# A change to a kernel

A Trainium2 kernel in raw Bass. Each change is traced through the code before it is run; then its result is given, and at the end why.

## The inputs

From the reference program:

~~~python
D_MODEL = 1024
BATCH = 1
SEQ = 256
DEPTH = 2
GRID_W = 64
CTX_LEN = 256
HEAD_DIM = 64
MIX_WIDTH = 1024
N_MOD = 9
FFN_HIDDEN = 2816
NORM_EPS = 1e-6
FOURIER_GROUPS = 4
FOURIER_WIDTH = FOURIER_GROUPS * HEAD_DIM
GLA_HEADS = 6
GLA_DK = 64
GLA_DV = 128
GLA_GATE_RANK = 16
GLA_TAU = 16.0
GLA_CHUNK = 64
CONV_GROUPS = 4
CONV_WIDTH = CONV_GROUPS * HEAD_DIM
CONV_TAPS = 3
DIFF_HEADS = 6
DIFF_DV = 2 * HEAD_DIM
Q_BLOCK = 128
ROPE_THETA = 10000.0
ROPE_AXIS_DIM = HEAD_DIM // 2
N_EVEN = (DEPTH + 1) // 2
N_ODD = DEPTH // 2
EVEN_SPLITS = (FOURIER_WIDTH, GLA_HEADS * GLA_DK, GLA_HEADS * GLA_DK, GLA_HEADS * GLA_DV, GLA_HEADS * GLA_DV, GLA_GATE_RANK, GLA_GATE_RANK)
EVEN_IN = sum(EVEN_SPLITS)
ODD_SPLITS = (CONV_WIDTH, CONV_WIDTH, CONV_WIDTH, DIFF_HEADS * 2 * HEAD_DIM, DIFF_HEADS * 2 * HEAD_DIM, DIFF_HEADS * DIFF_DV)
ODD_IN = sum(ODD_SPLITS)
N_MIXERS = 2
RET_QK_DIM = 256
RET_HEADS = D_MODEL // RET_QK_DIM
RET_V_DIM = 2 * RET_QK_DIM
RET_CHUNK = 128
def setup_inputs(seed=0):
    out = dict(first_inputs(seed))
    for name, value in second_inputs(seed + 1).items():
        if name != "x":
            out[name + "_2"] = value
    return out
def setup_inputs(seed=0):
    import zlib
    import numpy as np
    out = dict(_drawn_inputs(seed))
    spreads = {}
    factors = {'ada_b': 2.928,
     'norm_ffn1': 4.454,
     'norm_ffn2': 4.954,
     'gla_gate_b': 6.765,
     'gla_norm': 5.666,
     'conv_b': 187.438,
     'lambda_q1': 8.0,
     'lambda_k1': 8.0,
     'lambda_q2': 3.47,
     'diff_norm': 25.463,
     'rel_bias_2': 5.267}
    for name, (base, spread) in spreads.items():
        noise = np.random.default_rng([zlib.crc32(name.encode()), seed]).standard_normal(out[name].shape)
        drawn = base * np.exp(spread * noise) if base else spread * noise
        out[name] = jnp.asarray(drawn.astype(out[name].dtype))
    for name, factor in factors.items():
        out[name] = (out[name] * factor).astype(out[name].dtype)
    return out
~~~

## The kernel

This version passes the check below. Parts that the changes do not touch are left out, as marked.

~~~python
import math
from contextlib import ExitStack
import numpy as np
import concourse.bass as bass
from concourse import mybir
P = 128
F32 = mybir.dt.float32
F32R = mybir.dt.float32r
ALU = mybir.AluOpType
ACT = mybir.ActivationFunctionType
AX = mybir.AxisListType.X
D = 1024
KC = D // P
T = 256
TB = T // P
FFN = 2816
FC = FFN // P
HALVES = ((0, 12), (12, 10))
EPS_RMS = 1e-6
EPS_LN = 1e-5
MODS = 9
GLA_HEADS, GLA_DK, GLA_DV, GLA_CHUNK, GLA_TAU = 6, 64, 128, 64, 16.0
NCH = 2 * T // GLA_CHUNK
DIFF_HEADS, HD = 6, 64
LAM_INIT = 0.8 - 0.6 * math.exp(-0.3)
RET_HEADS, RET_DK, RET_DV = 4, 256, 512
ATT_HEADS, ATT_GROUPS = 16, 3
DILATED = ((128, 1), (512, 4), (2048, 16))
NUM_BUCKETS, MAX_DISTANCE = 32, 2048
ALPHA = 4 ** 0.25
NEG = -1e30
SMALL = [("cond", 2 * KC), ("ada_b", 2 * MODS * KC), ("norm_ffn1", 2 * KC), ("norm_mix", 2 * KC),
# ... lines 33 to 35 left out
SMALL_AT = {}
# ... lines 37 to 40 left out
SMALL_N = _at
XN, MID, TEMPS, WORK = 0, 32768, 90496, 106880
UNIT = 2048
NRAW, NSPLIT = 4, 3
class Engine:
    def __init__(self, sem):
        self.sem, self.count, self.steps, self.first = sem, 0, [], []
    def do(self, op, *after, signal=True):
        waits = [t for t in (*self.first, *after) if t is not None]
        self.first = []
        self.steps.append([waits, op, signal])
        if signal:
            self.count += 1
            return (self.sem, self.count)
        return None
    def last(self):
        if not self.steps:
            return None
        if not self.steps[-1][2]:
            self.steps[-1][2] = True
            self.count += 1
        return (self.sem, self.count)
    def emit(self, eng):
        seen = {}
        for waits, op, signal in self.steps:
# ... lines 66 to 76 left out
    def __init__(self, tiles):
        self.tiles, self.order, self.readers = tiles, list(range(len(tiles))), [()] * len(tiles)
    def take(self):
        b = self.order.pop(0)
        return b, self.tiles[b], self.readers[b]
    def free(self, b, *readers):
        self.readers[b] = readers
        self.order.append(b)
class Unit:
    pass
class Recorder:
    def __init__(self, hi, lo, raw):
        self.plan, self.tiles = [], (hi, lo, raw)
    def take(self, w, k0, kn, c0, cn, split=True):
        self.plan.append((w, k0, kn, c0, cn, split))
        u = Unit()
        u.hi, u.lo, u.raw = (t[:, 0, 0:kn * cn].rearrange("p (k c) -> p k c", k=kn) for t in self.tiles)
        u.ready = ()
        return u
    def done(self, unit, token):
        pass
class Weights:
    def __init__(self, plan, hi, lo, raw, sync, sems, act, dve, pool):
        self.plan, self.hi, self.lo, self.raw = plan, hi, lo, raw
        self.sync, self.sems, self.act, self.dve, self.pool = sync, sems, act, dve, pool
        self.loaded = self.split = self.taken = 0
        self.raw_free = [()] * NRAW
        self.split_free = [()] * NSPLIT
        self.split_slot = 0
        self.units = []
    def load_tile(self):
# ... lines 108 to 112 left out
        u.raw = self.raw[:, slot, 0:kn * cn].rearrange("p (k c) -> p k c", k=kn)
        src = w[k0 * P:(k0 + kn) * P, c0:c0 + cn].rearrange("(k p) c -> p k c", p=P)
        self.sync.do(lambda e: e.dma_start(u.raw, src).then_inc(self.sems[slot], 16), *self.raw_free[slot], signal=False)
        u.loaded = (self.sems[slot], 16 * (i // NRAW + 1))
        u.ready = (u.loaded,)
        self.raw_free[slot] = None
# ... lines 119 to 124 left out
        raw, hi, lo = self.raw[:, u.slot, 0:n], self.hi[:, s, 0:n], self.lo[:, s, 0:n]
# ... lines 126 to 131 left out
        self.raw_free[u.slot] = (a, b)
# ... lines 133 to 151 left out
    def take(self, w, k0, kn, c0, cn, split=True):
        self.pump()
        u = self.units[self.taken]
        assert self.taken < self.split and self.plan[self.taken][1:] == (k0, kn, c0, cn, split)
        self.taken += 1
        return u
    def done(self, u, token):
        if u.is_split:
            self.split_free[u.split_slot] = (token,)
        else:
            self.raw_free[u.slot] = (token,)
        self.pump()
class Program:
    def __init__(self, nc, io, handles, engines, stream):
        self.nc, self.io, self.h = nc, io, handles
        self.pe, self.act_e, self.dve, self.pool, self.sync = engines
        self.w = stream
        self.banks = Banks(handles["psum"])
        self.ada_next = 0
        self.loads = 0
        self.mod_ready = {}
    def mm(self, out, lhsT, rhs, start, stop, *after, signal=False, loose=False):
        return self.pe.do(lambda e: e.matmul(out, lhsT, rhs, start=start, stop=stop,
                                             skip_group_check=loose), *after, signal=signal)
    def transpose(self, out, in_, *after, signal=False):
        ident = self.h["ident"]
        return self.pe.do(lambda e: e.transpose(out, in_, ident[:, :]), *after, signal=signal)
    def act(self, out, in_, func, *after, scale=1.0, bias=0.0, accum=None):
        if accum is None:
            return self.act_e.do(lambda e: e.activation(out, in_, func, bias=bias, scale=scale), *after)
        return self.act_e.do(lambda e: e.activation(out, in_, func, bias=bias, scale=scale,
                                                    accum_out=accum), *after)
    def tt(self, out, a, b, op, *after, eng=None):
        return (eng or self.dve).do(lambda e: e.tensor_tensor(out, a, b, op), *after)
    def ts(self, out, a, s1, s2, op0, op1, *after, eng=None):
        if s2 is None:
            return (eng or self.dve).do(lambda e: e.tensor_scalar(out, a, s1, None, op0), *after)
        return (eng or self.dve).do(lambda e: e.tensor_scalar(out, a, s1, s2, op0, op1), *after)
    def stt(self, out, a, s, b, op0, op1, *after):
        return self.dve.do(lambda e: e.scalar_tensor_tensor(out, a, s, b, op0, op1), *after)
    def scan(self, out, keep, a, *after):
        return self.dve.do(lambda e: e.tensor_tensor_scan(out, keep, a, 0.0, ALU.mult, ALU.add), *after)
    def recip(self, out, a, *after):
        return self.dve.do(lambda e: e.reciprocal(out, a), *after)
    def rmax(self, out, a, *after):
        return self.dve.do(lambda e: e.tensor_reduce(out, a, AX, ALU.max, negate=True), *after)
    def copy(self, out, a, *after):
        return self.dve.do(lambda e: e.tensor_copy(out, a), *after)
    def load(self, dst, src, *after):
        sem = self.h["load_sems"][self.loads]
        self.loads += 1
        self.sync.do(lambda e: e.dma_start(dst, src).then_inc(sem, 16), *after, signal=False)
        return (sem, 16)
    def place(self, name, at, shape, dtype=F32):
        key = (name, at)
        if key not in self.h["placed"]:
            self.h["placed"][key] = self.nc.alloc_sbuf_tensor_at(name, shape, dtype, offset=self.h["work"] + at)
        return self.h["placed"][key]
    def barrier(self):
        tokens = [e.last() for e in (self.pe, self.act_e, self.dve, self.pool)]
        for e in (self.pe, self.act_e, self.dve, self.pool):
            e.first = list(tokens)
        return tokens
    def small(self, name, a=0, b=None):
        s, e = SMALL_AT[name]
        return self.h["small"][:, s + a:(e if b is None else s + b)]
    def product3(self, out, a_hi, a_lo, b_hi, b_lo, start, stop, *after, signal=False):
        self.mm(out, a_hi, b_hi, start, False, *after)
        self.mm(out, a_hi, b_lo, False, False)
        return self.mm(out, a_lo, b_hi, False, stop, signal=signal)
    def project(self, u, c, x, n, bank, after, ks=range(KC), k0=0, start=True, stop=True, cols=0):
        ks = list(ks)
        for i, k in enumerate(ks):
            t = self.product3(bank[:, 0:n], u.hi[:, k - k0, c:c + P], u.lo[:, k - k0, c:c + P],
                              x.hi[:, k, cols:cols + n], x.lo[:, k, cols:cols + n],
                              start and i == 0, stop and i == len(ks) - 1,
                              *u.ready, *x.ready[k], *(after if i == 0 else ()), signal=i == len(ks) - 1)
        return t
    def project_first(self, units, x, n, **kw):
        jobs = [(u, c, *self.banks.take()) for u in units for c in (0, P)]
        for k in range(KC):
            out = []
            for u, c, b, bank, free in jobs:
                t = self.product3(bank[:, 0:n], u.hi[:, k, c:c + P], u.lo[:, k, c:c + P], x.hi[:, k, 0:n], x.lo[:, k, 0:n],
                                  k == 0, k == KC - 1, *u.ready, *x.ready[k], *free, signal=k == KC - 1)
                out.append((b, bank, t))
        return out
    def project_tiles(self, w, cols, x, n, between=lambda: None):
        for i in range(0, len(cols), 2):
            pair = cols[i:i + 2]
            if i == 0 and len(pair) == 2:
                us = [self.w.take(w, 0, KC, c, 256) for c in pair]
                done = self.project_first(us, x, n)
                for q, u in enumerate(us):
                    self.w.done(u, done[2 * q + 1][2])
                    yield done[2 * q:2 * q + 2]
                between()
            else:
                for c in pair:
                    u = self.w.take(w, 0, KC, c, 256)
                    done = []
                    for q in range(2):
                        b, bank, free = self.banks.take()
                        done.append((b, bank, self.project(u, q * P, x, n, bank, free)))
                    self.w.done(u, done[1][2])
                    yield done
                    between()
    def project_rows(self, u, cn, x, tb, bank, after):
        for k in range(KC):
            t = self.product3(bank[:, 0:cn], x.hi[:, k, tb * P:(tb + 1) * P], x.lo[:, k, tb * P:(tb + 1) * P],
                              u.hi[:, k, 0:cn], u.lo[:, k, 0:cn], k == 0, k == KC - 1,
                              *u.ready, *x.ready[k], *(after if k == 0 else ()), signal=k == KC - 1)
        return t
    def ada_step(self):
        if self.ada_next >= 2 * MODS * 4:
            self.ada_finish()
            return
        h = self.h
        i = self.ada_next
        self.ada_next += 1
        layer, c = divmod(i, MODS * 4)
        u = self.w.take(self.io["ada_w"][layer], 0, KC, c * 256, 256, split=False)
        b, bank, free = self.banks.take()
        for k in range(KC):
            g = k % 4
            t = self.mm(bank[32 * g:32 * g + 32, 0:256], h["cs"][:, k, :], u.raw[:, k, :], k < 4, k >= 4,
                        *u.ready, self.cs_ready, *free, signal=k >= 4)
        self.w.done(u, t)
        s = i % 2
        e = self.act(h["ada_rows"][:, s, :], bank[:, 0:256], ACT.Copy, t, *self.ada_free[s])
        self.banks.free(b, e)
        self.ada_finish()
        self.ada_open = (i, s, e, layer * MODS * KC + 2 * c)
# ... lines 285 to 290 left out
        b, bank, free = self.banks.take()
# ... lines 292 to 300 left out
    def ada_until(self, layer, part):
        last = (layer * MODS + part + 1) * 4
        while self.ada_next < last:
            self.ada_step()
        if last - 1 not in self.mod_ready:
            self.ada_finish()
        return self.mod_ready[last - 1]
    def mod(self, layer, part):
        at = (layer * MODS + part) * KC
        return self.h["mod"][:, at:at + KC, :]
    def square_sum(self, k, src, n, *after):
        h = self.h
        if k == 0:
            self.sum_tok = self.act(h["acc"][:, 0:n], src, ACT.Square, *after, *self.acc_free)
            return
        s = k % 2
        t = self.act(h["sq"][:, s, 0:n], src, ACT.Square, *after, *self.sq_free[s])
        self.sum_tok = self.tt(h["acc"][:, 0:n], h["acc"][:, 0:n], h["sq"][:, s, 0:n], ALU.add, t, self.sum_tok,
                               eng=self.pool)
        self.sq_free[s] = (self.sum_tok,)
# ... lines 321 to 337 left out
    def rms_rows(self, n, width, eps, sum_tok):
        h = self.h
        sb, stat, sfree = self.banks.take()
        for tb in range(n // P):
            t = self.mm(stat[:, tb:tb + 1], h["acc"][:, tb * P:(tb + 1) * P], h["ones"][:, 0:1], True, True,
                        sum_tok, *sfree, signal=True)
        self.acc_free = (t,)
        rb, rows, rfree = self.banks.take()
        read, toks = self.columns_to_rows(stat, t, n // P, width, eps, [(rows, tb * P, rfree) for tb in range(n // P)])
        self.banks.free(sb, read)
        return rb, rows, toks[-1]
# ... lines 349 to 354 left out
        rb, rows, rt = self.rms_rows(n, D, EPS_RMS, sum_tok)
# ... lines 356 to 374 left out
    def split_into(self, hi, lo, src, *after, free=()):
        a = self.act(hi, src, ACT.Copy, *after, *free)
        b = self.tt(lo, src, hi.bitcast(F32), ALU.subtract, a, *after, *free)
        return [a, b]
    def ffn(self, w_in, w_out, x, n, update, between=lambda: None, before_down=lambda half: None):
# ... lines 380 to 384 left out
        def gated(q, b, bank, t):
            gates[q] = self.act(h["sg"][:, q, 0:n], bank[:, 0:n], ACT.Silu, t, *self.sg_free[q])
            self.banks.free(b, gates[q])
# ... lines 388 to 427 left out
                    u = self.w.take(w_out, j0 + part * hk, hk, c * 256, 256)
                    ends = []
                    for q in range(2):
                        t = self.project(u, q * P, hid, n, pair[q][1], pair[q][2],
                                         ks=range(part * hk, part * hk + hk), k0=part * hk, start=part == 0, stop=part == 1)
                        ends.append(t)
                    self.w.done(u, t)
                for q in range(2):
                    d = update(2 * c + q, pair[q][1], ends[q], half)
                    self.banks.free(pair[q][0], d)
                between()
            hid_free = (t,)
    def gated_update(self, layer, part, factor, n, last_half=1):
        h = self.h
        hT = h["hT"]
        def gate():
            mt = self.ada_until(layer, part)
            self.gate_ready = self.ts(h["gate"][:, :, :], self.mod(layer, part), factor, None, ALU.mult, None, mt,
                                      *self.gate_free)
        def update(k, bank, ready, half):
            ends = []
            for c in range(n // T):
                cs = slice(c * T, (c + 1) * T)
                ends.append(self.stt(hT[:, k, cs], bank[:, cs], h["gate"][:, k, c:c + 1], hT[:, k, cs], ALU.mult, ALU.add,
                                     ready, self.gate_ready, *self.h_ready))
            self.gate_free = (ends[-1],)
            self.h_tok[k] = ends[-1]
            if half == last_half:
                self.square_sum(k, hT[:, k, 0:n], n, *ends)
            return ends[-1]
        return gate, update
    def mix_out(self, w_out, x, n, update, kn=KC):
# ... lines 460 to 478 left out
        self.x_free = (t,)
    def evac(self, dst, bank, t, eng="act", func=ACT.Copy, scale=1.0, *after):
        if eng == "act":
            return self.act(dst, bank, func, t, *after, scale=scale)
        return self.copy(dst, bank, t, *after)
    def even_mixer(self, x):
        h, io, n = self.h, self.io, 2 * T
        w = io["even_w_in"]
        q = self.place("gla_q", MID, [P, 3, n])
        k = self.place("gla_k", MID + 6144, [P, 3, n])
        v = self.place("gla_v", MID + 12288, [P, 4, 768])
        r = self.place("gla_r", MID + 24576, [P, 6, n])
        zf = self.place("gla_zf", MID + 36864, [P, 4, 256])
        zg = self.place("gla_zg", MID + 40960, [P, n])
        gw = self.place("gla_gw", MID + 43008, [P, 2, 384])
        fy = self.place("four_y", MID + 46080, [P, 2, n])
        bar = self.barrier()
        z = self.pool.do(lambda e: e.memset(gw[96:128, :, :], 0.0), *bar)
        gwt = [self.load(gw[96 + 16 * d:112 + 16 * d, d, :], io["gate_w"][d], z, *bar) for d in range(2)]
        qk = []
        for c, done in enumerate(self.project_tiles(w, [256, 512, 768], x, n, self.ada_step)):
            for j, (b, bank, t) in enumerate(done):
                m = 2 * c + j
                dst = q[:, m, :] if m < 3 else k[:, m - 3, :]
                e = self.act(dst, bank[:, :], ACT.Copy, t, scale=GLA_DK ** -0.5 if m < 3 else 1.0)
                self.banks.free(b, e)
                qk.append(e)
        u = self.w.take(w, 0, KC, 2592 - P, P)
        b, bank, free = self.banks.take()
        t = self.project(u, 0, x, n, bank, free)
        self.w.done(u, t)
        zgt = self.act(zg[96:128, :], bank[96:128, :], ACT.Copy, t)
        self.banks.free(b, zgt)
        def rows(c0, dst, c):
            u = self.w.take(w, 0, KC, c0, 256)
            ends = []
            for tb in range(4):
                b, bank, free = self.banks.take()
                t = self.project_rows(u, 256, x, tb, bank, free)
                e = self.copy(dst[:, tb, c:c + 256], bank[:, 0:256], t)
                self.banks.free(b, e)
                ends.append(e)
            self.w.done(u, t)
            self.ada_step()
            return ends
        zft = rows(0, zf, 0)
        vt = [e for c in range(3) for e in rows(1024 + 256 * c, v, 256 * c)]
        rt = []
# ... lines 527 to 537 left out
        bar = self.barrier()
# ... lines 539 to 607 left out
        def decays(m):
            for d, o in enumerate(dirs):
                w_ = o.sets[m % 2]
                line = o.ls[:, :] if d == 0 else o.ls[:, ::-1]
                o.t6 = self.scan(line, seg[:, :], line, o.t5, cseg)
                ends = by_chunk(o.ls[:, :])[:, :, 63:64] if d == 0 else by_chunk(o.ls[:, :])[:, :, 0:1]
                w_.dec_t = self.act(w_.dec[:, :], ends, ACT.Exp, o.t6, *w_.free, scale=inv)
                w_.e1 = self.act(w_.qd[:, :], o.ls[:, :], ACT.Exp, o.t6, *w_.free, scale=inv)
                w_.e2 = self.act(w_.kd[:, :], o.ls[:, :], ACT.Exp, o.t6, *w_.free, scale=-inv)
                o.d1 = self.tt(by_chunk(o.l[:, :]), ends.broadcast_to([P, NCH, GLA_CHUNK]), by_chunk(o.ls[:, :]),
                               ALU.subtract, o.t6, o.t5)
                w_.e3 = self.act(w_.ks[:, :], o.l[:, :], ACT.Exp, o.d1, *w_.free, scale=inv)
        def decayed(m):
            for o in dirs:
                w_ = o.sets[m % 2]
                w_.qd_t = self.tt(w_.qd[:, :], w_.qd[:, :], q[:, m, :], ALU.mult, w_.e1, *qk)
                w_.kd_t = self.tt(w_.kd[:, :], w_.kd[:, :], k[:, m, :], ALU.mult, w_.e2, *qk, eng=self.pool)
                w_.ks_t = self.tt(w_.ks[:, :], w_.ks[:, :], k[:, m, :], ALU.mult, w_.e3, *qk)
# ... lines 626 to 713 left out
        bar = self.barrier()
# ... lines 715 to 717 left out
        for hd in range(6):
# ... lines 719 to 721 left out
            if len(taken) == 6:
                break
        read, toks = self.columns_to_rows(sbank, t, 24, GLA_DV, EPS_RMS, outs)
        self.banks.free(sbank_b, read)
        for hd in range(6):
            y = self.stt(r[:, hd, :], r[:, hd, :], self.small("gla_norm"), taken[hd][1][:, :], ALU.mult, ALU.mult,
                         toks[4 * hd + 3])
            self.banks.free(taken[hd][0], y)
            self.x.ready.append(self.split_into(xh[:, 2 + hd, :], xl[:, 2 + hd, :], r[:, hd, :], y))
        return self.x
    def rope(self, dst, src, cos, sin, rot, n, *after):
        b, bank, free = self.banks.take()
        t = self.mm(bank[:, 0:n], rot, src, True, True, *after, *free, signal=True)
        s = self.rope_i % 2
        self.rope_i += 1
        h = self.h
        t1 = self.tt(h["rt"][:, s, 0:n], bank[:, 0:n], sin, ALU.mult, t, *self.rt_free[s])
        self.banks.free(b, t1)
        t2 = self.tt(dst, src, cos, ALU.mult, t, *after, eng=self.pool)
        t3 = self.tt(dst, dst, h["rt"][:, s, 0:n], ALU.add, t1, t2)
        self.rt_free[s] = (t3,)
        return t3
    def odd_mixer(self, x):
        h, io = self.h, self.io
        w = io["odd_w_in"]
        q = self.place("df_q", MID, [P, 6, T])
        k = self.place("df_k", MID + 6144, [P, 6, 2 * T])
        v = self.place("df_v", MID + 18432, [P, 4, 768])
        z3 = self.place("df_z", MID + 30720, [P, 3, 2, T])
        cs = self.place("df_cs", MID + 36864, [P, 2, T])
        rot = self.place("df_rot", MID + 38912, [P, P])
        raw = self.place("df_raw", MID + 39424, [P, 4, T])
        h["rt"] = self.place("df_rt", MID + 43520, [P, 2, T])
        self.rt_free = [(), ()]
        y = self.place("df_y", MID + 45568, [P, 8, T])
        bar = self.barrier()
        ccs = self.load(cs[:, :, :], io["axial"], *bar)
        crot = self.load(rot[:, :], io["axial_rot"], *bar)
        lam = self.small("lambdas")
        lv = h["lam"]
        t = self.tt(lv[0:64, 0:2], lam[0:64, 0:2], lam[0:64, 2:4], ALU.mult)
        b, bank, free = self.banks.take()
        t = self.mm(bank[:, 0:2], h["ones"][0:64, :], lv[0:64, 0:2], True, True, t, *free, signal=True)
        t = self.act(lv[:, 2:4], bank[:, 0:2], ACT.Exp, t)
        self.banks.free(b, t)
        t = self.tt(lv[:, 4:5], lv[:, 3:4], lv[:, 2:3], ALU.subtract, t)
        lam_t = self.ts(lv[:, 5:6], lv[:, 4:5], -LAM_INIT, None, ALU.add, None, t)
        zt = []
        for c, done in enumerate(self.project_tiles(w, [0, 256, 512], x, T, self.ada_step)):
            for j, (b, bank, t) in enumerate(done):
                e = self.act(z3[:, c, j, :], bank[:, 0:T], ACT.Copy, t)
                self.banks.free(b, e)
                zt.append(e)
        qt, kt = [], []
        raw_free = [()] * 4
        i = 0
        for part, dst, toks in ((0, q, qt), (1, k, kt)):
            for c in range(3):
                u = self.w.take(w, 0, KC, 768 + 768 * part + 256 * c, 256)
                for j in range(2):
                    m = 2 * c + j
                    n = T * (1 + part)
                    b, bank, free = self.banks.take()
                    t = self.project(u, j * P, x, n, bank, free)
                    s = i % 4
                    i += 1
                    e = self.act(raw[:, s, :], bank[:, 0:T], ACT.Copy, t, *raw_free[s])
                    if part:
                        e2 = self.act(k[:, m, T:2 * T], bank[:, T:2 * T], ACT.Copy, t)
                        toks.append(e2)
                        self.banks.free(b, e2)
                    else:
                        self.banks.free(b, e)
                    e = self.rope(dst[:, m, 0:T], raw[:, s, :], cs[:, 0, :], cs[:, 1, :], rot[:, :], T, e, ccs, crot)
                    raw_free[s] = (e,)
                    toks.append(e)
                self.w.done(u, t)
                self.ada_step()
        vt = []
        for c in range(3):
            u = self.w.take(w, 0, KC, 2304 + 256 * c, 256)
            for tb in range(4):
                b, bank, free = self.banks.take()
                t = self.project_rows(u, 256, x, tb, bank, free)
                e = self.copy(v[:, tb, 256 * c:256 * c + 256], bank[:, 0:256], t)
                self.banks.free(b, e)
                vt.append(e)
            self.w.done(u, t)
            self.ada_step()
        conv_y = []
        for j in range(2):
            u_ = z3[:, 1, j, :]
            tap = [self.small("conv_w", 2 * a + j, 2 * a + j + 1) for a in range(3)]
            t = self.tt(u_, z3[:, 1, j, :], z3[:, 2, j, :], ALU.mult, *zt)
            t = self.ts(y[:, j, :], u_, tap[1], self.small("conv_b", j, j + 1), ALU.mult, ALU.add, t)
            t = self.stt(y[:, j, 1:T], u_[:, 0:T - 1], tap[0], y[:, j, 1:T], ALU.mult, ALU.add, t)
            t = self.stt(y[:, j, 0:T - 1], u_[:, 1:T], tap[2], y[:, j, 0:T - 1], ALU.mult, ALU.add, t)
            conv_y.append(self.tt(y[:, j, :], y[:, j, :], z3[:, 0, j, :], ALU.mult, t, *zt))
        bar = self.barrier()
        NS = 3
        e_ = self.place("df_e", XN, [P, NS, 2, 2 * T])
        aT = self.place("df_aT", XN + 12288, [P, NS, 4, P])
# ... lines 824 to 845 left out
        def combine(i):
            c = sc[:, i, :]
            a, e1 = e_[:, i % NS, 0, :], e_[:, i % NS, 1, :]
            t = self.recip(c[:, 6:8], c[:, 4:6], *st[i])
            t1 = self.tt(c[:, 7:8], c[:, 7:8], h["lam"][:, 5:6], ALU.mult, t, lam_t)
            t2 = self.ts(a, a, c[:, 6:7], None, ALU.mult, None, t, *st[i])
            t3 = self.stt(a, e1, c[:, 7:8], a, ALU.mult, ALU.add, t1, t2)
            st[i] = t3
        def turn(i):
            b, bank, free = self.banks.take()
            for kb in range(4):
                t = self.transpose(bank[:, kb * P:(kb + 1) * P], e_[:, i % NS, 0, kb * P:(kb + 1) * P], st[i], *free,
                                   signal=kb == 3)
            e_free[i % NS] = (t,)
            e = self.act(aT[:, i % NS, :, :], bank[:, :].rearrange("p (a b) -> p a b", a=4), ACT.Copy, t, *aT_free[i % NS])
            self.banks.free(b, e)
            st[i] = e
# ... lines 863 to 890 left out
        bar = self.barrier()
# ... lines 892 to 898 left out
        read, toks = self.columns_to_rows(sbank, self.stat_t, 12, DIFF_HEADS and 2 * HD, EPS_RMS, outs)
# ... lines 900 to 907 left out
        return self.x
    def residual_update(self, first):
        hT = self.h["hT"]
        def update(k, bank, ready, half):
# ... lines 912 to 924 left out
    def layer_norm(self, which, split=True):
        h, hT = self.h, self.h["hT"]
        b, bank, free = self.banks.take()
# ... lines 928 to 935 left out
        rb, rows, rt = self.rms_rows(T, D, EPS_LN, self.sum_tok)
# ... lines 937 to 939 left out
        for k in range(KC):
            g = self.small("ln_gain", which * KC + k, which * KC + k + 1)
            bb = self.small("ln_bias", which * KC + k, which * KC + k + 1)
            s = k % 2
            t = self.stt(h["tmp"][:, s, 0:T], hT[:, k, 0:T], g, rows[:, 0:T], ALU.mult, ALU.mult, rt, d[k], *self.tmp_free[s])
            o = self.ts(hT[:, k, 0:T], h["tmp"][:, s, 0:T], bb, None, ALU.add, None, t, eng=self.pool)
            ready_h.append(o)
            if split:
                e = self.act(x.hi[:, k, 0:T], h["tmp"][:, s, 0:T], ACT.Identity, t, *self.x_free, bias=bb)
                f = self.stt(x.lo[:, k, 0:T], h["tmp"][:, s, 0:T], bb, x.hi[:, k, 0:T].bitcast(F32), ALU.add, ALU.subtract,
                             e, t, *self.x_free)
                self.tmp_free[s] = (o, e, f)
                x.ready.append([e, f])
            else:
                self.tmp_free[s] = (o,)
        self.banks.free(rb, t)
        self.h_ready = tuple(ready_h)
        return x
    def retention(self, x):
        h, io = self.h, self.io
        w = io["ret_w_in"]
        q = self.place("rt_q", MID, [P, 8, T])
        k = self.place("rt_k", MID + 8192, [P, 8, T])
        v = self.place("rt_v", MID + 16384, [P, TB, 2048])
        gate = self.place("rt_g", MID + 32768, [P, 16, T])
        cs = self.place("rt_cs", MID + 49152, [P, 2, 2, T])
        raw = self.place("rt_raw", MID + 53248, [P, 2, T])
        rot = self.place("rt_rot", MID + 55296, [P, P])
        h["rt"] = self.place("rt_rt", MID + 55808, [P, 2, T])
        self.rt_free = [(), ()]
        bar = self.barrier()
        ccs = self.load(cs[:, :, :, :], io["ret_rope"], *bar)
        crot = self.load(rot[:, :], io["pair_rot"], *bar)
        qk = []
        raw_free = [(), ()]
        for c, done in enumerate(self.project_tiles(w, [256 * c for c in range(8)], x, T)):
            for j, (b, bank, t) in enumerate(done):
                m = 2 * c + j
                e = self.act(raw[:, j, :], bank[:, 0:T], ACT.Copy, t, *raw_free[j])
                self.banks.free(b, e)
                dst = q[:, m, :] if m < 8 else k[:, m - 8, :]
                e = self.rope(dst, raw[:, j, :], cs[:, 0, m % 2, :], cs[:, 1, m % 2, :], rot[:, :], T, e, ccs, crot)
                raw_free[j] = (e,)
                qk.append(e)
        vt = []
        for c in range(8):
            u = self.w.take(w, 0, KC, 2048 + 256 * c, 256)
            for tb in range(TB):
                b, bank, free = self.banks.take()
                t = self.project_rows(u, 256, x, tb, bank, free)
                e = self.copy(v[:, tb, 256 * c:256 * c + 256], bank[:, 0:256], t)
                self.banks.free(b, e)
                vt.append(e)
            self.w.done(u, t)
        gt = []
        for c in range(8):
            u = self.w.take(w, 0, KC, 4096 + 256 * c, 256)
            for j in range(2):
                b, bank, free = self.banks.take()
                t = self.project(u, j * P, x, T, bank, free)
                e = self.act(gate[:, 2 * c + j, :], bank[:, 0:T], ACT.Silu, t)
                self.banks.free(b, e)
                gt.append(e)
            self.w.done(u, t)
        bar = self.barrier()
        dec = self.place("rt_dec", XN, [P, 4, 384])
        S = self.place("rt_S", XN + 6144, [P, 2, 384])
        yb = self.place("rt_y", XN + 9216, [P, 2, 4, T])
        sqr = self.place("rt_sq", XN + 17408, [P, 4, T])
        cdec = self.load(dec[:, :, :], io["decay"], *bar)
        s_free = [(), ()]
        y_free = [(), ()]
        sq_free = ()
        for hd in range(RET_HEADS):
            s = hd % 2
            b, bank, free = self.banks.take()
            for jb, (i0, i1, at) in enumerate(((0, T, 0), (P, T, T))):
                for c in range(2):
                    t = self.mm(bank[:, at:at + i1 - i0], k[:, 2 * hd + c, jb * P:(jb + 1) * P], q[:, 2 * hd + c, i0:i1],
                                c == 0, c == 1, *qk, *free, signal=c == 1)
            st = self.tt(S[:, s, :], bank[:, 0:384], dec[:, hd, :], ALU.mult, t, cdec, *s_free[s])
            self.banks.free(b, st)
# ... lines 1022 to 1043 left out
            for tb in range(TB):
                for c in range(4):
                    t = self.mm(sbank[:, tb:tb + 1], sqr[:, c, tb * P:(tb + 1) * P], h["ones"][:, 0:1], c == 0, c == 3,
                                ds[c][1], *sfree, signal=c == 3)
            sq_free = (t,)
            rb, rows, rfree = self.banks.take()
            read, toks = self.columns_to_rows(sbank, t, TB, RET_DV, EPS_LN, [(rows, tb * P, rfree) for tb in range(TB)])
            self.banks.free(sb_, read)
            for c in range(4):
                y = self.tt(yb[:, s, c, :], yb[:, s, c, :], rows[:, 0:T], ALU.mult, toks[-1], ds[c][0], ds[c][1])
                f = self.tt(gate[:, hd * 4 + c, :], gate[:, hd * 4 + c, :], yb[:, s, c, :], ALU.mult, y, *gt, eng=self.pool)
            y_free[s] = (f,)
            self.banks.free(rb, y)
        bar = self.barrier()
        r = Unit()
        r.hi = self.place("rt_hi", MID, [P, 16, T], F32R)
        r.lo = self.place("rt_lo", MID + 16384, [P, 16, T], F32R)
        r.ready = [self.split_into(r.hi[:, c, :], r.lo[:, c, :], gate[:, c, :]) for c in range(16)]
        return r
    def dilated(self, x):
        h, io = self.h, self.io
        w = io["attn_w_in"]
        NQ = ATT_GROUPS * 8
        q = self.place("at_q", MID, [P, NQ, T])
        k = self.place("at_k", MID + 24576, [P, NQ, T])
        v = self.place("at_v", MID + 49152, [P, TB, 3072])
        bar = self.barrier()
        qt = []
        for part, dst in ((0, q), (1, k)):
            for c, done in enumerate(self.project_tiles(w, [3072 * part + 256 * c for c in range(12)], x, T)):
                for j, (b, bank, t) in enumerate(done):
                    e = self.act(dst[:, 2 * c + j, :], bank[:, 0:T], ACT.Copy, t)
                    self.banks.free(b, e)
                    qt.append(e)
        vt = []
        for c in range(12):
            u = self.w.take(w, 0, KC, 6144 + 256 * c, 256)
            for tb in range(TB):
                b, bank, free = self.banks.take()
                t = self.project_rows(u, 256, x, tb, bank, free)
                e = self.copy(v[:, tb, 256 * c:256 * c + 256], bank[:, 0:256], t)
                self.banks.free(b, e)
                vt.append(e)
            self.w.done(u, t)
        bar = self.barrier()
        NB = 2
        bias = self.place("at_bias", XN, [P, NB, 3, T])
        e_ = self.place("at_e", XN + 6144, [P, 2, 3 * T + 3 * P])
        pT = self.place("at_pT", XN + 15360, [P, 9, P])
        o = self.place("at_o", XN + 19968, [P, TB, D])
        sc = self.place("at_sc", XN + 28160, [P, 16, 8])
        wide = self.place("at_wide", XN + 28672, [16, 2, 384])
        oh = self.place("at_onehot", XN, [32, 3, 384])
        mk = self.place("at_mask", XN + 6144, [16, 3, 384])
        coh = self.load(oh[:, :, :], io["onehot"], *bar)
        cmk = self.load(mk[:, :, :], io["dist_mask"], *bar)
        rel = self.small("rel_bias")
        toks = []
        stored = []
        for g in range(3):
            b, bank, free = self.banks.take()
            t = self.mm(bank[0:16, 0:384], rel[0:32, 16 * g:16 * g + 16], oh[:, g, :], True, True, coh, *free, signal=True)
            t = self.tt(wide[:, g % 2, :], bank[0:16, 0:384], mk[:, g, :], ALU.add, t, cmk, *(stored[g - 2:g - 1] if g >= 2 else ()))
            self.banks.free(b, t)
            stored.append(self.load(io["bias_rows"][g], wide[:, g % 2, :], t))
        nbar = self.barrier()
        bias_t = {}
        bias_free = [list(nbar)] * NB
        def fetch(hd):
            s = hd % NB
            src = self.io["bias_windows"](hd)
            bias_t[hd] = self.load(bias[:, s, :, :], src, *stored, *bias_free[s])
# ... lines 1116 to 1121 left out
        def scores(hd):
# ... lines 1123 to 1131 left out
            E = e_[:, s, :]
# ... lines 1133 to 1191 left out
        bar = self.barrier()
# ... lines 1193 to 1197 left out
        for c in range(KC):
            b, bank, free = self.banks.take()
            for tb in range(TB):
                t = self.transpose(bank[:, tb * P:(tb + 1) * P], o[:, tb, c * P:(c + 1) * P], *free, signal=tb == 1)
            e = self.copy(oT[:, c, :], bank[:, 0:T], t)
            self.banks.free(b, e)
            r.ready.append(self.split_into(r.hi[:, c, :], r.lo[:, c, :], oT[:, c, :], e))
        return r
    def run(self, stop=99):
        h, io = self.h, self.io
        hT = h["hT"]
        self.acc_free = self.coef_free = self.gate_free = self.rs_free = self.x_free = ()
        self.sq_free = [(), ()]
        self.sq2_free = [(), ()]
        self.tmp_free = [(), ()]
        self.sg_free = [(), ()]
        self.diag_free = [(), (), (), ()]
        self.ada_free = [(), ()]
        self.ada_open = None
        self.h_tok = [None] * KC
        self.rope_i = 0
        self.x = Unit()
        self.x.hi = self.place("x_hi", XN, [P, KC, 2 * T], F32R)
        self.x.lo = self.place("x_lo", XN + 16384, [P, KC, 2 * T], F32R)
        self.small_ready = self.load(h["small"][:, :], io["small"])
        hl = self.load(hT[:, :, :], io["hT"])
        ci = self.load(h["ident"][:, :], io["ident"])
        o1 = self.pool.do(lambda e: e.memset(h["ones"][:, :], 1.0))
        o2 = self.pool.do(lambda e: e.memset(h["mean"][:, :], 1.0 / D))
        o3 = self.pool.do(lambda e: e.memset(h["eps"][:, 0:1], EPS_RMS))
        o4 = self.pool.do(lambda e: e.memset(h["eps"][:, 1:2], EPS_LN))
        o5 = self.pool.do(lambda e: e.memset(h["one"][:, :], 1.0))
        z = self.pool.do(lambda e: e.memset(h["cs"][:, :, :], 0.0))
        self.fold_ready = self.load(h["fold"][:, :], io["fold"])
        self.cs_ready = self.act(h["cs"][:, :, 0:2], self.small("cond").rearrange("p (k c) -> p k c", c=2), ACT.Silu,
                                 self.small_ready, z)
        self.h_ready = (hl,)
        for e in (self.pe, self.act_e, self.dve):
            e.first = [o5, ci, self.small_ready]
        for k in range(KC):
            self.square_sum(k, hT[:, k, :], 2 * T, hl)
        def layer(l, n2):
            x = self.prenorm(hT, 2 * T, l, "norm_ffn1", 0, self.h_ready, self.sum_tok)
            gate, upd = self.gated_update(l, 2, 0.5, 2 * T)
            self.ffn(io["ffn1_w_in"][l], io["ffn1_w_out"][l], x, 2 * T, upd, between=self.ada_step,
                     before_down=lambda half: gate() if half == 0 else None)
            self.h_ready = tuple(self.h_tok)
            if stop <= 10 * l + 1:
                return True
# ... lines 1247 to 1262 left out
        rb, rows, rt = self.rms_rows(T, D, EPS_RMS, self.sum_tok)
# ... lines 1264 to 1273 left out
        self.h_ready = tuple(rd)
# ... lines 1275 to 1286 left out
    def finish(self):
        t = [e.last() for e in (self.pe, self.act_e, self.dve, self.pool)]
        sem = self.h["out_sem"]
        hT, out = self.h["hT"], self.io["out"]
        self.sync.do(lambda e: e.dma_start(out, hT[:, :, 0:T]).then_inc(sem, 16), *t, signal=False)
        self.sync.do(lambda e: e.wait_ge(sem, 16), signal=False)
def build(nc, io, stop=99):
    with ExitStack() as ctx:
        def sb(name, shape, dt=F32):
            return ctx.enter_context(nc.sbuf_tensor(name, shape, dt))
        def sem(name):
            return ctx.enter_context(nc.semaphore(name))
        h = {
            "hT": sb("hT", [P, KC, 2 * T]), "small": sb("small", [P, SMALL_N]), "ident": sb("ident", [P, P]),
            "ones": sb("ones", [P, P]), "mean": sb("mean", [P, P]), "eps": sb("eps", [P, 2]), "one": sb("one", [P, 1]),
            "cs": sb("cs", [P, KC, 32]), "fold": sb("fold", [P, 2]), "mod": sb("mod", [P, 2 * MODS * KC, 2]), "coef": sb("coef", [P, KC, 2]),
# ... lines 1303 to 1305 left out
        raw = sb("w_raw", [P, NRAW, UNIT])
# ... lines 1307 to 1311 left out
        h["psum"] = [ctx.enter_context(nc.psum_tensor(f"bank{i}", [P, 512], F32)) for i in range(8)]
# ... lines 1313 to 1315 left out
        def place(name, at, shape):
            return nc.alloc_sbuf_tensor_at(name, shape, F32, offset=h["work"] + at)
# ... lines 1318 to 1325 left out
        def engines():
            return [Engine(sems[n]) for n in ("pe", "act", "dve", "pool")] + [Engine(None)]
# ... lines 1328 to 1336 left out
        def _(e):
            eng[4].emit(e)
        @block.tensor
        def _(e):
            eng[0].emit(e)
        @block.scalar
        def _(e):
            eng[1].emit(e)
        @block.vector
        def _(e):
            eng[2].emit(e)
        @block.gpsimd
        def _(e):
            eng[3].emit(e)
def shape_constants():
    f = np.float32
    out = {"ident": np.eye(P, dtype=f)}
    out["fold"] = np.tile(np.eye(32, 2), (4, 1))
# ... lines 1355 to 1379 left out
    rot = np.zeros((P, P))
# ... lines 1381 to 1386 left out
    rot = np.zeros((P, P))
# ... lines 1388 to 1414 left out
def chunks(v):
    return v.reshape(-1, P).T
def tall(v):
    return np.concatenate([v, np.zeros((P - v.shape[0], v.shape[1]), v.dtype)], 0)
WEIGHTS = ["ada_w", "ffn1_w_in", "ffn1_w_out", "ffn2_w_in", "ffn2_w_out", "mix_w_out"]
PLAIN = {"even_w_in": "even_w_in", "odd_w_in": "odd_w_in", "ret_w_in": "ret_w_in_2", "ret_w_out": "ret_w_out_2",
         "attn_w_in": "attn_w_in_2", "attn_w_out": "attn_w_out_2"}
PAIRS = {"ffn_w_up": "ffn_w_up_2", "ffn_w_down": "ffn_w_down_2"}
def kernel(stop=99, **inp):
# ... lines 1424 to 1426 left out
    small = {
        "cond": np.stack([chunks(a["c"][0]), chunks(a["c_ctx"])], 2).reshape(P, -1),
        "ada_b": chunks(a["ada_b"]), "norm_ffn1": chunks(a["norm_ffn1"]), "norm_mix": chunks(a["norm_mix"]),
        "norm_ffn2": chunks(a["norm_ffn2"]), "final_norm": chunks(a["final_norm"]), "gate_b": chunks(a["gla_gate_b"]),
        "gla_norm": chunks(a["gla_norm"]), "conv_w": chunks(a["conv_w"]), "conv_b": chunks(a["conv_b"]),
        "lambdas": tall(np.concatenate([a["lambda_q1"], a["lambda_q2"], a["lambda_k1"], a["lambda_k2"]], 0).T),
# ... lines 1433 to 1447 left out
    io = {n: nc.dram_tensor("in_" + n, v.shape, F32, kind="ExternalInput").ap() for n, v in arrays.items()}
    out = nc.dram_tensor("out_T", [P, KC, T], F32, kind="ExternalOutput")
    io["out"] = out.ap()
    rows = nc.dram_tensor("bias_rows", [ATT_GROUPS, ATT_HEADS, 384], F32, kind="Internal")
# ... lines 1452 to 1458 left out
~~~

## The check

Each version is built for the chip and then run in the instruction-level simulator with its race detector on. The run must end, and the outputs must be finite and agree with the reference within bounds. A version can fail by a data race, a semaphore race, a deadlock, NaN or inf, wrong values, a read of memory that it has not written, or a refusal by the build. The simulator fills memory that was never written with NaN and refuses most reads of bytes that still belong to an earlier tile. The race detector takes semaphore waits and drains, with what follows from them, as order. Queue order serves between TensorE's matmuls and transposes, except in the row-tile case below; on another engine it does not order a compute instruction's write after an earlier compute instruction's read, whatever the distance. It also counts as data races, when nothing orders them, two engines on one PSUM bank and 32-partition quadrant, reads included; two matmuls from different row tiles of one tiling mode into one bank and quadrant; and two Pool instructions in which different Q7 cores both read or both write the same 16 partitions, the cores being counted from each operand's start partition. A wait on an engine's compute instruction covers its earlier compute instructions. Most reads of SBUF or PSUM bytes last written under another tensor's name are refused, padding included.

## Change 1, to the kernel above

~~~diff
--- before.py
+++ after.py
@@ -437,6 +437,7 @@
                     self.banks.free(pair[q][0], d)
                 between()
             hid_free = (t,)
+        self.mid_free = (t,)
     def gated_update(self, layer, part, factor, n, last_half=1):
         h = self.h
         hT = h["hT"]
@@ -492,8 +493,9 @@
         zg = self.place("gla_zg", MID + 40960, [P, n])
         gw = self.place("gla_gw", MID + 43008, [P, 2, 384])
         fy = self.place("four_y", MID + 46080, [P, 2, n])
-        bar = self.barrier()
-        z = self.pool.do(lambda e: e.memset(gw[96:128, :, :], 0.0), *bar)
+        bar = self.mid_free
+        z = self.pool.do(lambda e: e.memset(gw[96:128, :, :], 0.0), *bar, self.pool.last())
+        self.pool.first = [z]
         gwt = [self.load(gw[96 + 16 * d:112 + 16 * d, d, :], io["gate_w"][d], z, *bar) for d in range(2)]
         qk = []
         for c, done in enumerate(self.project_tiles(w, [256, 512, 768], x, n, self.ada_step)):
@@ -741,6 +743,14 @@
         t3 = self.tt(dst, dst, h["rt"][:, s, 0:n], ALU.add, t1, t2)
         self.rt_free[s] = (t3,)
         return t3
+    def rope_later(self, done, *args):
+        self.rope_flush()
+        self.rope_open = (done, args)
+    def rope_flush(self):
+        if self.rope_open is not None:
+            done, args = self.rope_open
+            self.rope_open = None
+            done(self.rope(*args))
     def odd_mixer(self, x):
         h, io = self.h, self.io
         w = io["odd_w_in"]
@@ -754,18 +764,9 @@
         h["rt"] = self.place("df_rt", MID + 43520, [P, 2, T])
         self.rt_free = [(), ()]
         y = self.place("df_y", MID + 45568, [P, 8, T])
-        bar = self.barrier()
+        bar = self.mid_free
         ccs = self.load(cs[:, :, :], io["axial"], *bar)
         crot = self.load(rot[:, :], io["axial_rot"], *bar)
-        lam = self.small("lambdas")
-        lv = h["lam"]
-        t = self.tt(lv[0:64, 0:2], lam[0:64, 0:2], lam[0:64, 2:4], ALU.mult)
-        b, bank, free = self.banks.take()
-        t = self.mm(bank[:, 0:2], h["ones"][0:64, :], lv[0:64, 0:2], True, True, t, *free, signal=True)
-        t = self.act(lv[:, 2:4], bank[:, 0:2], ACT.Exp, t)
-        self.banks.free(b, t)
-        t = self.tt(lv[:, 4:5], lv[:, 3:4], lv[:, 2:3], ALU.subtract, t)
-        lam_t = self.ts(lv[:, 5:6], lv[:, 4:5], -LAM_INIT, None, ALU.add, None, t)
         zt = []
         for c, done in enumerate(self.project_tiles(w, [0, 256, 512], x, T, self.ada_step)):
             for j, (b, bank, t) in enumerate(done):
@@ -792,9 +793,11 @@
                         self.banks.free(b, e2)
                     else:
                         self.banks.free(b, e)
-                    e = self.rope(dst[:, m, 0:T], raw[:, s, :], cs[:, 0, :], cs[:, 1, :], rot[:, :], T, e, ccs, crot)
-                    raw_free[s] = (e,)
-                    toks.append(e)
+                    def turned(t, s=s, toks=toks):
+                        raw_free[s] = (t,)
+                        toks.append(t)
+                    self.rope_later(turned, dst[:, m, 0:T], raw[:, s, :], cs[:, 0, :], cs[:, 1, :], rot[:, :], T, e, ccs,
+                                    crot)
                 self.w.done(u, t)
                 self.ada_step()
         vt = []
@@ -807,7 +810,17 @@
                 self.banks.free(b, e)
                 vt.append(e)
             self.w.done(u, t)
+            self.rope_flush()
             self.ada_step()
+        lam = self.small("lambdas")
+        lv = h["lam"]
+        t = self.tt(lv[0:64, 0:2], lam[0:64, 0:2], lam[0:64, 2:4], ALU.mult)
+        b, bank, free = self.banks.take()
+        t = self.mm(bank[:, 0:2], h["ones"][0:64, :], lv[0:64, 0:2], True, True, t, *free, signal=True)
+        t = self.act(lv[:, 2:4], bank[:, 0:2], ACT.Exp, t)
+        self.banks.free(b, t)
+        t = self.tt(lv[:, 4:5], lv[:, 3:4], lv[:, 2:3], ALU.subtract, t)
+        lam_t = self.ts(lv[:, 5:6], lv[:, 4:5], -LAM_INIT, None, ALU.add, None, t)
         conv_y = []
         for j in range(2):
             u_ = z3[:, 1, j, :]
@@ -963,24 +976,26 @@
         v = self.place("rt_v", MID + 16384, [P, TB, 2048])
         gate = self.place("rt_g", MID + 32768, [P, 16, T])
         cs = self.place("rt_cs", MID + 49152, [P, 2, 2, T])
-        raw = self.place("rt_raw", MID + 53248, [P, 2, T])
-        rot = self.place("rt_rot", MID + 55296, [P, P])
-        h["rt"] = self.place("rt_rt", MID + 55808, [P, 2, T])
+        rot = self.place("rt_rot", MID + 53248, [P, P])
+        h["rt"] = self.place("rt_rt", MID + 53760, [P, 2, T])
+        raw = self.place("rt_raw", TEMPS + 2048, [P, 4, T])
         self.rt_free = [(), ()]
-        bar = self.barrier()
+        bar = self.mid_free
         ccs = self.load(cs[:, :, :, :], io["ret_rope"], *bar)
         crot = self.load(rot[:, :], io["pair_rot"], *bar)
         qk = []
-        raw_free = [(), ()]
+        raw_free = [()] * 4
         for c, done in enumerate(self.project_tiles(w, [256 * c for c in range(8)], x, T)):
             for j, (b, bank, t) in enumerate(done):
                 m = 2 * c + j
-                e = self.act(raw[:, j, :], bank[:, 0:T], ACT.Copy, t, *raw_free[j])
+                e = self.act(raw[:, m % 4, :], bank[:, 0:T], ACT.Copy, t, *raw_free[m % 4])
                 self.banks.free(b, e)
                 dst = q[:, m, :] if m < 8 else k[:, m - 8, :]
-                e = self.rope(dst, raw[:, j, :], cs[:, 0, m % 2, :], cs[:, 1, m % 2, :], rot[:, :], T, e, ccs, crot)
-                raw_free[j] = (e,)
-                qk.append(e)
+                def turned(t, s=m % 4):
+                    raw_free[s] = (t,)
+                    qk.append(t)
+                self.rope_later(turned, dst, raw[:, m % 4, :], cs[:, 0, m % 2, :], cs[:, 1, m % 2, :], rot[:, :], T, e, ccs,
+                                crot)
         vt = []
         for c in range(8):
             u = self.w.take(w, 0, KC, 2048 + 256 * c, 256)
@@ -991,6 +1006,7 @@
                 self.banks.free(b, e)
                 vt.append(e)
             self.w.done(u, t)
+            self.rope_flush()
         gt = []
         for c in range(8):
             u = self.w.take(w, 0, KC, 4096 + 256 * c, 256)
@@ -1067,7 +1083,6 @@
         q = self.place("at_q", MID, [P, NQ, T])
         k = self.place("at_k", MID + 24576, [P, NQ, T])
         v = self.place("at_v", MID + 49152, [P, TB, 3072])
-        bar = self.barrier()
         qt = []
         for part, dst in ((0, q), (1, k)):
             for c, done in enumerate(self.project_tiles(w, [3072 * part + 256 * c for c in range(12)], x, T)):
@@ -1216,6 +1231,7 @@
         self.ada_open = None
         self.h_tok = [None] * KC
         self.rope_i = 0
+        self.rope_open = None
         self.x = Unit()
         self.x.hi = self.place("x_hi", XN, [P, KC, 2 * T], F32R)
         self.x.lo = self.place("x_lo", XN + 16384, [P, KC, 2 * T], F32R)
~~~

### Trace

**Step 1. The diff, hunk by hunk.**
- `ffn`: `self.mid_free = (t,)` keeps the token of the last down-projection on TensorE.
- `even_mixer`: `bar` becomes `mid_free`. The memset of `gw[96:128]` also waits for `self.pool.last()`, and `self.pool.first = [z]`.
- `rope_later` / `rope_flush`: one rope is kept open and issued later.
- `odd_mixer`: the entry barrier becomes `mid_free`; the lambda block moves after the value projections; ropes are deferred and flushed in the `vt` loop.
- `retention`: the entry barrier becomes `mid_free`; `rot` goes to MID+53248, `rt` to MID+53760, and `raw` to TEMPS+2048 with four slots; ropes are deferred.
- `dilated`: the entry barrier is removed.
- `run`: `rope_open = None`.

**Step 2. What does `mid_free` cover?** In `ffn`, `t = self.project(...)` with `signal=i == len(ks) - 1` is the last reader of `hid`. `self.w.done(u, t)`, `update` and `between()` do not rebind it. Its matmuls wait for `x.ready[k]` of `hid`, so the writers of `hid` precede it. The Trainium skill states that matmuls complete in program order, so the last token covers earlier reads. The placement lines of `hid` are left out. Twelve chunks of 512 fp32 in two parts take 49152 bytes, which fits MID's 57728.

**Step 3. The `gw` memset.** Its bytes are MID+43008 to 46080, possibly under the old `hid`. It waits for `mid_free`, so old readers and writers are done. A Pool operand starting at partition 96 uses cores 0 and 1 for 96-127, while a full operand uses cores 6 and 7 there. Can neighbours collide? The Trainium skill's GPSIMD page says consecutive Pool instructions are no barrier between cores. The earlier side is closed by `self.pool.last()`, the later side by `self.pool.first = [z]`, which the next `do` consumes. The two gate loads wait for `z` and write 96-111 and 112-127. Closed.

**Step 4. Other first writes in `even_mixer`.** `q` and `k` are written by `self.act(dst, bank[:, :], ACT.Copy, t, ...)`, `zg` after its projection, and `zf` and `v` by `copy(..., t)`. Each `t` is a TensorE token later than `mid_free`. The order thus reaches ScalarE and VectorE without the barrier. `fy` is written in omitted code, after at least these projections. Closed for the printed writers.

**Step 5. `odd_mixer` entry.** `cs` (MID+36864) and `rot` (MID+38912) are DMA destinations waiting for `mid_free`. `raw` is written after a projection. `rt` is written by VectorE after the rope matmul `t`. `y[:, j, :]`, at MID+45568, is written after `zt`, whose ScalarE tokens followed projections. All are ordered after the `ffn` reads.

**Step 6. Deferred ropes in `odd_mixer`.** Trip i=0 writes slot 0 and opens rope 0. Trip 1 writes slot 1, then flushes rope 0, which sets `raw_free[0]`. Trip 4 rewrites slot 0 with `*raw_free[0]`, already set. Middle trip i=6 changes from `q` to `k`: it flushes rope 5, and the default `toks=toks` sends its token to `qt`. Last trip i=11 leaves rope 11 open, flushed in the first `vt` trip, so `kt` is complete before the scores. Does a late closure see the wrong slot? `s=s` binds it. The other arguments are evaluated at the call. `t` in `turned` is a parameter, so `self.w.done(u, t)` still gets the projection.

**Step 7. Banks.** A flush takes one bank after the current bank was freed. `project_first` holds at most four of eight, so `order.pop(0)` finds one. In part 1 the bank is freed with `e2`, which covers `e` on the same engine. The flushed matmul waits `*free`. Closed.

**Step 8. Lambda block.** The operands are the same and `lam_t` is bound before `combine`. `small` and `ones` were made ready at the start of `run` through `small_ready` and `o5`. The chain VectorE, TensorE, ScalarE, VectorE passes a token at each link. The last `ts` takes no token of the subtract it reads, as before the move. Is that read unordered? Which same-engine dependencies `emit` adds is left out, so this step does not establish it; the diff leaves the pair adjacent.

**Step 9. Retention layout.** `rt_cs` ends at MID+53248, `rot` at MID+53760, and `rt` at MID+55808, below 57728. Formerly `rt` ended at MID+57856, 128 bytes into TEMPS; that overlap is gone. `raw` takes TEMPS+2048 to TEMPS+6144, also clear of `gate` and `cs`. Step 8's open pair is untouched by this.

**Step 10. Who used TEMPS+2048 before?** The placements of the temporaries are left out. If it is `sq`, its last readers are Pool adds; `rms_rows` makes TensorE wait for `sum_tok`, and ScalarE's first `raw` write waits for a later TensorE token. If it is `tmp`, a Pool reader outside `x.ready` could matter, as `o` in `layer_norm`. The norm before retention is not printed in full. This is the least certain spot. Every `raw` byte read by a rope is first written under `rt_raw`.

**Step 11. Retention slots.** m=0 to 3 fill slots 0 to 3. m=4 needs rope 0, flushed at m=1. m=15 uses slot 3, with rope 11 flushed at m=12. Rope 15 is flushed in the first `vt` trip, before `*qk` is consumed. The loads wait for `mid_free`; no printed code writes MID between.

**Step 12. `dilated`.** The deleted `bar` had no reader before its reassignment. `q` and `k` writes follow TensorE tokens. `v` spans MID+49152 to MID+73728 and enters TEMPS at byte 8576 of row tb=0, column 2144, so first at c=8. Could Pool's `o` from `layer_norm` still read `tmp`? By then 24 query/key units and eight value units have passed. `Weights` is handed `pool`; if a late split runs there, `*u.ready` brings its token to TensorE and on to the copy. The split lines are left out, so this closes only on likelihood.

**Step 13. Recording pass.** The sequence of `w.take` calls is unchanged, and `rope_open` is reset in each `run`, so the plan assertion in `take` still matches.

**Step 14. Weighing.** No printed line gives a fault. The riskiest new access is ScalarE's write of `rt_raw` over the shared temporaries; the projection token `t`, behind `x.ready` and `sum_tok`, orders it for the likely layout. Second is VectorE's `v` over `tmp`. A pass is forecast, with a data race as the main alternative.

Verdict before the run: it passes the check (chance of passing: 81 in 100).

### Result

The version failed with a data race.

~~~text
RaceCondition: Single-core race (core 0)
WRITE(at_v_123) without proper synchronization with prior op READ(tmp_51) which is Pool instruction #156, but this WRITE is only synchronized with Pool instructions through #155.
Prior Instruction I-26641 :  PL TensorScalarPtr wait:S[s_dve]>=1458 out=[dt.float32@hT_set+3072:[[4096, 128], [1, 256]]] in=[dt.float32@tmp_51_set:[[1024, 128], [1, 256]], dt.float32@small_set+282:[[348, 128], [1, 1]]] op0=AluOpType.add reverse0=False op1=AluOpType.bypass reverse1=False apply_transpose=False is_tensor_scalar_addr=False is_scalar_tensor_tensor=False is_tensor_tensor_scan=False negate_second_output=False  update:S[s_pool]++1
Current Instruction I-25466 : DVE TensorCopy wait:S[s_pe]>=1310 out=[dt.float32@at_v_123_set+3584:[[6144, 128], [1, 256]]] in=[dt.float32@bank1_set:[[512, 128], [1, 256]]]  update:S[s_dve]++1
~~~

## Trying a fix

VectorE writes `at_v` from element 3584 while Pool #156 may still read slot 0 of `tmp`; the order reaches only #155. 3584 is 3072 + 512: `tb` = 1, `c` = 2. Its bytes start at MID+49152+14336, which is TEMPS+5760. Step 12 suspected this reader, but placed the first entry into TEMPS at `c` = 8 of row 0. Row 1 starts at TEMPS+3712 already. The reader adds a bias into `hT` at 3072, chunk 6: it is `o` in `layer_norm`, absent from `x.ready`, so the copy's TensorE token does not bring it. The deleted barrier in `dilated` did. The `v` copies need a Pool token that covers both last `o` reads, chunk 7 in slot 1 included. One `self.pool.last()` taken at entry covers them without a barrier. The other printed mixers write their `v` inside MID.

~~~diff
--- before.py
+++ after.py
@@ -1084,4 +1084,5 @@
         k = self.place("at_k", MID + 24576, [P, NQ, T])
         v = self.place("at_v", MID + 49152, [P, TB, 3072])
+        temps_read = self.pool.last()
         qt = []
         for part, dst in ((0, q), (1, k)):
@@ -1097,5 +1098,5 @@
                 b, bank, free = self.banks.take()
                 t = self.project_rows(u, 256, x, tb, bank, free)
-                e = self.copy(v[:, tb, 256 * c:256 * c + 256], bank[:, 0:256], t)
+                e = self.copy(v[:, tb, 256 * c:256 * c + 256], bank[:, 0:256], t, temps_read)
                 self.banks.free(b, e)
                 vt.append(e)
~~~

Every `o` of the preceding `layer_norm` is recorded before `dilated` starts, so the token covers chunks 6 and 7 in both `tmp` slots. The ScalarE and VectorE readers of `tmp` already come through `x.ready` and the projection. The token names work recorded earlier, so it closes no cycle, and no space changes. The remaining risk is an unprinted user of TEMPS, on another engine, or a later fault that this message hid. A pass is likely. Chance of passing: 89 in 100.

The patched version passed the check.

The pass confirms that the `v` copies lacked order after Pool's work; it was not run on a chip. The patch cures that. It orders somewhat more than is needed: every copy takes the token, although row 0 at `c` = 0 to 7 stays clear of TEMPS, and the token may name a Pool step later than `o`. That the `layer_norm` comes just before `dilated` rests on left-out lines. The move of `rt_raw` was not tested alone.

## Why change 1 failed

The deciding rule is the message's: a write needs synchronization with the earlier read. The Trainium skill's architecture overview calls unsynced concurrent access a real hazard. Before the change, `barrier` put `self.pool.last()` into VectorE's `first` at `dilated`'s entry. On a chip the 24 query/key units in between make an actual overlap unlikely, but nothing forbids it; not run.

The trace in hindsight. Step 12 found the right pair and then let it go. Its "so first at c=8" follows only the `tb=0` row; the other row lies inside TEMPS from `c=0`.

It then closed the read on elapsed units and on a Pool token that a weight split might supply. Time is no order. `x.ready.append([e, f])` beside `ready_h.append(o)`, and `self.tmp_free[s] = (o, e, f)` with two slots, show that the last two `o` tokens reach no other engine through `x`. The step's remark that `bar` had no reader is true but settles nothing: the barrier acts through `e.first = list(tokens)`. The patched version restores only the Pool part of it, on the copies of `v`.

Step 8 is false too: the last `ts` ends in `ALU.add, None, t`, so it does take the subtract's token. The "open pair" of Step 9 repeats that error. Step 14 ranked `rt_raw` above the pair that failed.

To carry over. When a barrier before a buffer placed over shared temporaries is removed, compute the span of every row of the new tensor. Then follow the token of each last reader or writer of those bytes to the new writer, including readers, such as a Pool side output, that the consumers' ready list leaves out.
